# A change to a kernel

A Trainium2 kernel in raw Bass. Each change is traced through the code before it is run; then its result is given, and at the end why.

## The inputs

From the reference program:

~~~python
D_MODEL = 1024
BATCH = 1
SEQ = 1024
DEPTH = 1
D_MIX = 2 * D_MODEL
D_CONV = D_MIX // 2
D_LRU = D_MIX - D_CONV
CONV_GROUPS = 8
LRU_HEADS = 8
LRU_HEAD_DIM = D_LRU // LRU_HEADS
CONV_KERNEL = 31
SHORT_CONV = 4
LRU_C = 8.0
D_IN = 3 * D_CONV + 2 * D_LRU
EPS = 1e-6
GRID_W = 64
CTX_LEN = 256
N_MIXERS = 2
M_HEADS = 4
M_DV = D_MODEL // M_HEADS
M_DK = M_DV // 2
M_CHUNK = 128
M_PROJ = 2 * M_HEADS * M_DK + 2 * M_HEADS * M_DV + 4 * M_HEADS
F_GROUPS = 8
F_GROUP_DIM = D_MODEL // F_GROUPS
FFN_DIM = 2816
CONV_W = 3
_drawn_inputs = setup_inputs
def setup_inputs(seed=0):
    out = dict(first_inputs(seed))
    for name, value in second_inputs(seed + 1).items():
        if name != "x":
            out[name + "_2"] = value
    return out
def setup_inputs(seed=0):
    import zlib
    import numpy as np
    out = dict(_drawn_inputs(seed))
    spreads = {}
    factors = {'dw_b': 3.961,
     'cln_b': 6.651,
     'pw2_b': 3.675,
     'br': 8.0,
     'bi': 5.924,
     'ffn_conv_b_2': 7.823}
    for name, (base, spread) in spreads.items():
        noise = np.random.default_rng([zlib.crc32(name.encode()), seed]).standard_normal(out[name].shape)
        drawn = base * np.exp(spread * noise) if base else spread * noise
        out[name] = __import__('jax').numpy.asarray(drawn.astype(out[name].dtype))
    for name, factor in factors.items():
        out[name] = (out[name] * factor).astype(out[name].dtype)
    return out
~~~

## The kernel

This version passes the check below. Parts that the changes do not touch are left out, as marked.

~~~python
from contextlib import ExitStack
import concourse.bass as bass
from concourse import mybir
F32 = mybir.dt.float32
F32R = mybir.dt.float32r
ALU = mybir.AluOpType
ACT = mybir.ActivationFunctionType
ds = bass.ds
P = 128
EPS = 1e-6
BIG = 1e30
GRID = 64
def block_pair_kernel(nc, A, out):
    x, ctx = A["x"][0], A["ctx_2"][0]
    SEQ, D = x.shape
    CTX = ctx.shape[0]
    KD = D // P
    NT = SEQ // P
    NC = CTX // P
# ... lines 20 to 23 left out
    HEADS, DK, DV = 4, P, D // 4
    ALL = CTX + SEQ
    NCH = ALL // P
    HQ = HEADS * DK
    MP = A["m_in_w_2"].shape[2]
    GATE_ROW = MP - 4 * HEADS
# ... lines 30 to 32 left out
    VW = DV + 1
# ... lines 34 to 42 left out
    qkvo_d = dram("qkvo_d", [NCH, P, GATE_ROW // P, P])
# ... lines 44 to 76 left out
    with ExitStack() as ctxs:
# ... lines 78 to 93 left out
        for a, b, n in (("xsh", "w_ok", KD), ("xsl", "va_ok", KD), ("i_ok", "kw_ok", KD), ("r_ok", "t_ps", KD), ("th_ok", "e_ok", KD),
                        ("m2", "q2_ok", KD), ("mult_ok", "d_ok", KD), ("lx_sb", "s_ps", KD), ("ls_sb", "den_ps", KD), ("a_ok", "num_ps", KD),
# ... lines 96 to 112 left out
        def ev(name):
            name = shared.get(name, (name, 0))[0]
            if name not in sems:
                sems[name] = sem(name)
            return sems[name]
        BEGIN_AT_ONE = ("cs_free0", "cs_free1", "res_free0", "res_free1", "msum_ok", "xs_ok",
                        "lru_y", "v_ok", "cs_out", "proj_out0", "proj_out1", "h_out0", "h_out1",
                        "ffn_conv", "ffn_silu", "act_sb",
                        "cs_sb", "p_ok", "num_free", "act_out", "bx", "h_sb0", "h_sb1")
        def at(name, n):
            return ev(name), n + (1 if name in BEGIN_AT_ONE else shared.get(name, (name, 0))[1])
        with nc.sbuf_tensor("mod_tiles", [P, 2 * KD, SEQ], F32) as mod_t:
# ... lines 125 to 127 left out
        with nc.sbuf_tensor("ctx_memory", [P, 4 * SEQ], F32) as ctx_mem:
# ... lines 129 to 135 left out
        with nc.sbuf_tensor("combined_tokens", [P, 4, KD // 2, SEQ // 2], F32R) as CT:
# ... lines 137 to 163 left out
        rec_t = [sb(f"rec{d}", [P, HEADS]) for d in range(2)]
        PSA = ctxs.enter_context(nc.psum_tensor("PS", [P, 4 * SEQ], F32))
        PS = [PSA[:, SEQ * b:SEQ * (b + 1)] for b in range(4)]
# ... lines 167 to 196 left out
        ctx_t = SCR[:, VP + LP + 3 * SEQ:].rearrange("p (c d) -> p c d", c=NC)
# ... lines 198 to 205 left out
        H = [strips(mod_t[:, 0:KD, :], n) for n in range(4)] + [halves(ctx_mem[:, SEQ * n:SEQ * (n + 1)]) for n in range(4)]
        H_GATE = [strips(mod_t[:, KD:2 * KD, :], n) for n in range(4)] + [strips(B1, n) for n in range(4)]
        H_PS = (1, 0, 1, 2, 3, 2, 3, 2)
        def head(n, h):
            return H[n][:, h // 2, DV * (h % 2):DV * (h % 2 + 1)]
# ... lines 211 to 242 left out
        def bank_read(q):
            s, i = divmod(q, 7)
# ... lines 245 to 255 left out
        M = []
        for d, flat in enumerate((b1, b2)):
# ... lines 258 to 263 left out
            loaded = [("q", HQ, HEADS), ("k", HQ, HEADS), ("U", HQ, HEADS), ("M", HQ, HEADS), ("va", HEADS * VW, HEADS)]
# ... lines 265 to 267 left out
            for slot, (buf, off) in enumerate(((SCR, d * n_loaded), (flat, second_slot))):
                take(buf, off, *loaded)
                m["slots"].append({name: m[name] for name, _, _ in loaded} | {
                    "qk": buf[:, off:off + 2 * HQ].rearrange("p (k n) -> p k n", n=P),
# ... lines 272 to 277 left out
            assert take(flat, tail, ("kw", HQ, HEADS), ("p", HQ, HEADS)) <= KD * SEQ
            M.append(m)
        NCOL = 3 * 2 * HEADS
        COLS = b1[:, M[0]["cols"]:M[0]["cols"] + NCH * NCOL].rearrange("p (c n) -> p c n", n=NCOL)
        ECOL = b2[:, M[1]["cols"]:M[1]["cols"] + NCH * 4 * HEADS].rearrange("p (c n) -> p c n", n=4 * HEADS)
        ROWS = ctx_mem[0:NCOL, 0:ALL]
        def chunk_of(n, d):
            if isinstance(n, int):
                return n if d == 0 else (NC - 1 - n if n < NC else NC + NCH - 1 - n)
            return n if d == 0 else n * -1 + (NC + NCH - 1)
        def gate_col(cols, q, n, d):
            return cols[:, ds(chunk_of(n, d), 1), (2 * q + d) * HEADS:(2 * q + d + 1) * HEADS].rearrange("p a h -> p (a h)")
# ... lines 290 to 308 left out
            return 2 * j + 1
        def lx_unit(i):
            return 2 * KD + 3 * i
        def ls_unit(i):
            return 2 * KD + 3 * i + (1 if i < KD - 1 else 2)
        def cs_unit(i):
            return 2 * KD + 3 * i + (2 if i < KD - 1 else 1)
        G1 = Product(KD)
        G2, G3 = Product(KD), Product(KD)
        CX = Product(HQ // P, tiles=HQ // P + 1)
        Q_TILES, QK_TILES = HQ // P, 2 * HQ // P
        V_PASSES = [(blocks, half) for blocks in (range(0, NCH // 2), range(NCH // 2, NCH)) for half in range(2)]
        V_STEP = KD // 4
        V_UNITS = 4 * len(V_PASSES)
        V_BLOCKS = NCH // 2
        GxG, Gx = Product(1), Product(QK_TILES + V_UNITS + KD, tiles=QK_TILES + KD)
        O_UNIT = 1 + QK_TILES + V_UNITS
        PAIR = GxG.T % 2
        STORES = [(1 + QK_TILES + KD - n + 1) // 2 for n in range(2)]
        v_bias = T[2]
        v_stage = [b1[:, 2 * ALL + LATE * D + HALF * n:2 * ALL + LATE * D + HALF * (n + 1)] for n in range(3)]
        def proj_index(e):
            return e if e <= QK_TILES else e + V_UNITS
        def v_bank(n):
            b = (4 + n) % 8
            return part(PS[b // 2], b % 2)
        def v_weights(t):
            return t[:].rearrange("p k n -> p (k n)").rearrange("p (k n) -> p k n", k=V_STEP)
        def num_bank(h):
            return part(PS[2 + h // 2], h % 2)[:, 0:VW]
        DEN = PSA[:, 2 * SEQ:4 * SEQ].rearrange("p (h c) -> p h c", c=HALF)[:, :, DV:VW].rearrange("p h o -> p (h o)")
        G5 = Product(2 * KD)
        KT_BANK = G5.T % 2
# ... lines 342 to 347 stand in the diff
        down = [(k, min(KD, KF - k)) for k in range(0, KF, KD)]
        G7 = [Product(KD * (1 + (k + kc == KF))) for k, kc in down]
        LAST, LAST_KC, OUT_T = len(down) - 1, down[-1][1], (T[2], T[4])
        OUT_BANK = [3, 2, 3, G7[LAST].T % 2]
        Y_BANK = [3, G7[LAST].T % 2] * 2
        X_BANK = [(G7[LAST].T + 1) % 2, 2] * 2
        LATE_T = (T[1], T[5], T[6], T[0])
        IN_PSUM = {name: n + 1 for n, name in enumerate(("o0", "o1", "o2", "x0", "o3", "y0", "x1", "y1", "x2", "x3", "y2", "y3"))}
        IN_SBUF = {name: n + 1 for n, name in enumerate(("o0", "o1", "o2", "x0", "o3", "x1", "x2", "x3"))}
        def squared(t):
            return t + 1 if t < KD else 2 * t + 1 - KD
        LAST_UNIT = Product.unit
        def cols_of(w, k0, kc, c):
            return w[k0 * P:(k0 + kc) * P, :].rearrange("(k p) n -> p k n", p=P)[:, :, ds(c, P)]
        class Chain:
            def __init__(self, eng, name):
                self.eng, self.sem, self.base, self.i, self.n, self.k = eng, ev(name), 0, 0, 0, 0
            def loop(self, i, n):
                self.base, self.i, self.n, self.k = self.base + self.k, i, n, 0
            def done(self, times):
                assert self.k == self.n, (self.k, self.n)
                self.base, self.i, self.n, self.k = self.base + self.n * times, 0, 0, 0
            def sig(self, ins):
                self.k += 1
                ins.then_inc(self.sem, 1)
            def wait(self, back=0):
                self.eng.wait_ge(self.sem, self.i * self.n + (self.base + self.k - back))
            def link(self, ins):
                self.sig(ins)
                self.wait()
        def bc(a, n):
            return a.rearrange("p (h o) -> p h o", o=1).to_broadcast([a.shape[0], a.shape[1], n])
        def recurrence(eng, prepare, heads, readout=None):
            def pair(k, at4, seq, seq_next, more=True):
# ... lines 382 to 384 left out
                heads(k, at4 // 2, at4 % 2, seq)
            assert NC == 2 and NT % 2 == 0
# ... lines 387 to 395 left out
        def place_of(j, d):
            return ORDER.index(j if d == 0 else NT - 1 - j)
        def indices(k, slot, d):
            n, x = 2 * k + slot, 4 * k + (2 * slot + d)
            return n, x, n + -NC, x + -2 * NC
        block = ctxs.enter_context(nc.Block())
        @block.sync
        def _(sp):
# ... lines 404 to 424 left out
            def ada_load(n):
                if n >= 3:
                    sp.wait_ge(*at("ada_summed", early_sums(n - 2)))
                h, k = divmod(n, KD)
                w, c = (mod_w, 2 * D) if h == 0 else (ada_w, D * (h - 1))
                sp.dma_start(ada_t[n % 3], w[P * k:P * (k + 1), c:c + D]).then_inc(ev(f"ada_in{n % 3}"), 16)
            for t in range(2 * KD):
                k, c = t % KD, (D, 0)[t // KD]
                sp.dma_start(mod_t[:, t, :], mod_w[P * k:P * (k + 1), c:c + D]).then_inc(ev(f"mod_in{t // 2}"), 16)
# ... lines 434 to 493 left out
            def proj_unit(t, s):
                if QK_TILES < t < O_UNIT:
                    (_, half), u = V_PASSES[(t - QK_TILES - 1) // 4], (t - QK_TILES - 1) % 4
# ... lines 497 to 500 left out
                col0 = MP - P if t == 0 else (t - 1) * P if t <= QK_TILES else 2 * HQ + D + (t - O_UNIT) * P
                unit(GxG.U + t, (GxG.U + s) % 2, cols_of(m_in_w, 0, KD, col0))
            def proj_store(e, s):
                sp.wait_ge(*at("proj_sb", e + 1))
                row = e - 1 if e <= QK_TILES else e - 1 + KD
                dst, src = (gates_d, stage[s][P - 4 * HEADS:P, :]) if e == 0 else \
                    (qkvo_d[NC:NCH, :, row, :].rearrange("c p t -> p c t"), stage[s][:, CTX:ALL].rearrange("p (c t) -> p c t", t=P))
# ... lines 508 to 519 left out
            for c in range(NC):
                sp.dma_start(qkvo_d[c, :, Q_TILES:2 * Q_TILES, :], kctx[:, :, P * c:P * (c + 1)]).then_inc(ev("kctx_out"), 16)
# ... lines 522 to 534 left out
            sp.wait_ge(*at("x2_out", 16 * KD // 2))
            sp.wait_ge(*at("kctx_out", 16 * NC))
            sp.dma_start(RI[0:HEADS, :], gates_d[0:HEADS, :]).then_inc(ev("rows_in"), 16)
            sp.dma_start(UN[0][32:32 + HEADS, :], gates_d[2 * HEADS:3 * HEADS, :]).then_inc(ev("rows_in"), 16)
            sp.dma_start(v_bias, A["m_in_b_2"][0][2 * HQ:2 * HQ + D].rearrange("(o n) -> o n", o=1).to_broadcast([P, D])).then_inc(ev("v_bias_in"), 16)
            proj_store(1, 1)
            for t in range(2, 4):
                proj_store(t, t % 2)
            sp.wait_ge(*at("lf_sb", 1))
            sp.dma_start(lf_d.rearrange("h (a w) -> (h a) w", w=W), LS[:, 0, :]).then_inc(ev("lf_out"), 16)
            sp.wait_ge(*at("lf_out", 16))
            sp.dma_start(RF[0:HEADS, :], lf_d[0:HEADS, :]).then_inc(ev("rows_in"), 16)
            sp.dma_start(UN[1][32:32 + HEADS, :], lf_d[HEADS:2 * HEADS, :]).then_inc(ev("rows_in"), 16)
            for t in range(6, Q_TILES + 3):
                proj_unit(t, t % 2)
                proj_store(t - 2, t % 2)
            def rows_store():
                sp.wait_ge(*at("rows_sb", 1))
                for q, (f, b) in enumerate(zip(RQ, UN)):
                    for d, r in enumerate((f[0:HEADS, :], b[32:32 + HEADS, :])):
                        row = (2 * q + d) * HEADS
                        dst, src = (rows_d[row:row + HEADS, :], r) if q < 3 else \
                            (um_d[d][:, (q - 3) * HEADS:(q - 2) * HEADS, :].rearrange("c h t -> h c t"), r.rearrange("h (c t) -> h c t", t=P))
                        sp.dma_start(dst, src).then_inc(ev("rows_out"), 16)
            def late_load(n):
                if n == 0:
                    sp.wait_ge(*at("rows_out", 16 * 10))
                if n >= 4:
                    sp.wait_ge(*at("late_summed", n - 3))
                h, k = divmod(n, KD)
                sp.dma_start(late_t[n % 4], ada_w[P * k:P * (k + 1), D * (EARLY + h):D * (EARLY + h + 1)]).then_inc(ev(f"late_in{n % 4}"), 16)
            def chunk_load(n, d, slot, outputs=True):
                m = M[d]["slots"][slot]
# ... lines 568 to 574 stand in the diff
                if t != QK_TILES + 1:
                    proj_unit(t + 2, t % 2)
                if t == QK_TILES:
                    proj_unit(t + 3, (t + 1) % 2)
                if t <= QK_TILES:
                    proj_store(t, t % 2)
                elif t > QK_TILES + 4 and (t - QK_TILES - 1) % 4 == 0 and t <= O_UNIT:
                    v_store((t - QK_TILES - 5) // 4)
                if t >= O_UNIT:
                    proj_store(t - V_UNITS, t % 2)
                if t == QK_TILES:
                    rows_store()
                if t == O_UNIT + 1:
                    sp.wait_ge(*at("rows_out", 16 * 10))
                    for n in range(3):
                        sp.wait_ge(*at(f"v_out{n}", 16 * len(range(n, NCH * 2, 3))))
                    sp.dma_start(ROWS, rows_d[0:NCOL, :]).then_inc(ev("gate_rows_in"), 16)
                    for d in range(2):
                        chunk_load(0, d, 0, False)
                h = 2 * (t - QK_TILES - 2)
                for n in range(h, h + 2) if 0 <= h < LATE * KD else range(0):
                    late_load(n)
            def half_unit(t):
                unit(G5.U + t, (G5.U + t) % 2, cols_of(m_out_w, 0, KD, t % KD * P))
            def gate_load(n):
                sp.dma_start(by_block(H_GATE[n]), qkvo_d[NC + ORDER[n], :, GATE_ROW // P - KD:GATE_ROW // P, :].rearrange("p (a b) t -> p a b t", a=2)).then_inc(ev(f"o_in{n % 4}"), 16)
            for t in range(Gx.n - 1, Gx.n + 1):
                half_unit(t - Gx.n + 1)
                if t == Gx.n:
                    sp.wait_ge(*at("late_summed", LATE * KD))
                    sp.wait_ge(*at("late_ps", 1))
                    for d in range(2):
                        chunk_load(1, d, 1, False)
                proj_store(t - V_UNITS, t % 2)
            for s in range(2):
                sp.wait_ge(*at(f"proj_out{s}", 16 * len(range(s, QK_TILES + 1, 2))))
# ... lines 611 to 623 left out
            sp.wait_ge(*at("num_free", 2 * NT * HEADS))
# ... lines 625 to 695 left out
        def _(pool):
# ... lines 697 to 799 left out
            def q2(j, d, slot):
                m = M[d]["slots"][slot]
                pool.wait_ge(*at("w_ok", 2 * j + (2 * NC + d + 1)))
                pool.wait_ge(*at("dc_ps", HEADS * 2 * j + HEADS * (2 * NC + d - 1)))
                tt(M[d]["q2"], m["q"], m["U"], ALU.mult).then_inc(ev("q2_ok"), 1)
            def masked(j, d, slot):
                M_t = M[d]["slots"][slot]["M"]
                pool.wait_ge(*at(f"chunk_in{d}{slot}", 48 * ((j + NC) // 2) + 48))
                tt(M_t, M_t, mask[d][:].rearrange("p (o t) -> p o t", o=1).to_broadcast([P, HEADS, P]), ALU.add).then_inc(ev("d_ok"), 1)
            def read_norm(n):
                pool.wait_ge(*at(f"h_rec{n // 2}", 1))
                t, q = H[n].rearrange("p a (b e) -> p a b e", b=2), slice(HEADS * n, HEADS * (n + 1))
                tt(t, t, small[:, 5, q].rearrange("p (a b e) -> p a b e", a=2, e=1).to_broadcast([P, 2, 2, DV]), ALU.mult).then_inc(ev("hn_ok"), 1)
            READ_AT = {NT + 5: (0,), NT + 6: (1,), NT + 7: (2, 3)}
            pool.wait_ge(*at("proj_out0", 16 * STORES[0]))
            for y in range(2 * NT):
                j, d = divmod(y, 2)
# ... lines 817 to 871 left out
            for q in range(LAST_Q):
                q_low(q)
                s, i = divmod(q, 7)
# ... lines 875 to 901 left out
        def _(act):
            step = Chain(act, "act_step")
            f = nc.scalar.activation
            def high(U, slot, kc=KD):
                act.wait_ge(landed[slot], U // 2 * 16 + 16)
                act.wait_ge(unit_used, U + 1)
                f(wh[slot][:, 0:kc, :], raw[slot][:, 0:kc, :], ACT.Copy).then_inc(hi_done, 1)
            def high_at(base, i, kc=KD):
                act.wait_ge(landed[base % 2], 16 * i + 16 * (base // 2 + 1))
                act.wait_ge(unit_used, 2 * i + (base + 1))
                f(wh[base % 2][:, 0:kc, :], raw[base % 2][:, 0:kc, :], ACT.Copy).then_inc(hi_done, 1)
# ... lines 913 to 933 left out
            for c in range(NT + NC):
# ... lines 935 to 942 left out
            f(small[:, 1, 0:NT + NC], small[:, 0, 0:NT + NC], ACT.Sqrt, scale=1.0 / D, bias=eps[:]).then_inc(ev("rms"), 1)
# ... lines 944 to 947 left out
            f(lam4[:, 1, :], lam4[:, 0, :], ACT.Exp, scale=-1.0).then_inc(ev("lam_e"), 1)
            act.wait_ge(*at("diag", 1))
            for c in range(NC):
                step.sig(f(ctx_t[:, c, :], ctx_t[:, c, :], ACT.Copy, scale=small[:, 2, NT + c:NT + c + 1]))
# ... lines 952 to 954 left out
            for c in range(NC):
                step.sig(f(SCR[:, VP:VP + 2 * SEQ].rearrange("p (k t) -> p k t", k=KD)[:, :, c * P:(c + 1) * P],
                           PS[c][:].rearrange("p (k t) -> p k t", k=KD), ACT.Copy))
# ... lines 958 to 968 left out
            def hi(U):
                act.wait_ge(landed[U % 2], 16 * (U // 2 + 1))
                act.wait_ge(unit_used, U + 1)
                f(wh[U % 2][:], raw[U % 2][:], ACT.Copy).then_inc(hi_done, 1)
            def gates_high(i):
# ... lines 974 to 976 left out
                f(g_wh, g_raw, ACT.Copy).then_inc(ev("g_high"), 1)
# ... lines 978 to 981 left out
            def lx_evac(i):
# ... lines 983 to 985 left out
                f(lxpad[:, SHORT - 1:SHORT - 1 + SEQ], PS[1][:], ACT.Copy).then_inc(ev("lx_sb"), 1)
                act.wait_ge(*at("lx_sb", i + 1))
                act.sem_inc(taken[1], 1)
            def side_mult(j, m):
# ... lines 990 to 992 left out
                f(side_tmp[m % 2][:, 0:SEQ - d], B1[:, j, 0:SEQ - d], ACT.Copy, scale=PJ[:, j, TAPS - 1 - d:TAPS - d]).then_inc(ev("side_tmp"), 1)
            def side_init(j):
# ... lines 995 to 998 left out
                f(side_t[j][:, 0:d], bias.to_broadcast([P, d]), ACT.Copy).then_inc(ev("side_init"), 1)
                f(side_t[j][:, d:SEQ], B1[:, j, 0:SEQ - d], ACT.Identity, scale=PJ[:, j, TAPS - 1 - d:TAPS - d], bias=bias).then_inc(ev("side_init"), 1)
            act.wait_ge(*at("xl_L1", KD))
            for j in range(KD):
# ... lines 1003 to 1013 left out
                f(vc_t, PS[0][:], ACT.Copy).then_inc(ev("vc_ok"), 1)
# ... lines 1015 to 1028 left out
            def xs_high(i):
                act.wait_ge(*at("xs_ok", i + 1))
                f(xsH, xs_t, ACT.Copy).then_inc(ev("xsh"), 1)
# ... lines 1032 to 1039 left out
            def lru_high(k):
# ... lines 1041 to 1046 left out
                f(XH[:, k, :], lru_out[k], ACT.Copy).then_inc(ev("xh_G1"), 1)
            for i in range(KD):
# ... lines 1049 to 1067 left out
                f(th_t, r_t, ACT.Tanh, scale=pj(i, 5)).then_inc(ev("th_raw"), 1)
                f(a_t, r_t, ACT.Exp, scale=pj(i, 4)).then_inc(ev("a_ok"), 1)
# ... lines 1070 to 1072 left out
                f(r_t, r_t, ACT.Copy, bias=1.0).then_inc(ev("th_ok"), 1)
# ... lines 1074 to 1090 left out
            def g1_evac(t):
# ... lines 1092 to 1094 left out
                f(B2[:, t, :], PS[b][:], ACT.Copy).then_inc(taken[b], 1)
# ... lines 1096 to 1113 left out
            for k in range(KD):
# ... lines 1115 to 1119 left out
                step.link(f(T[2 + k % 2], B1[:, k, :], ACT.Silu, scale=pcol("cln_g", k), bias=pcol("cln_b", k)))
                x_used(G1, "x_used_G1", k)
                f(XH[:, k, :], T[2 + k % 2], ACT.Copy).then_inc(ev("xh_G2"), 1)
            tiles(G2, None)
            for k in range(KD):
# ... lines 1125 to 1128 left out
                f(XH[:, k, :], B1[:, k, :], ACT.Copy).then_inc(ev("xh_G3"), 1)
# ... lines 1130 to 1139 left out
            for k in range(KD):
                f(XCH[:, k, :], cn[:, k, :], ACT.Identity, scale=SC[:, 4, k:k + 1], bias=ADA[:, k, 1:2]).then_inc(ev("xh_c"), 1)
# ... lines 1142 to 1145 left out
            for t in range(CX.n):
                b = (CX.T + t) % 2
                act.wait_ge(unit_used, CX.U + t + 3)
                f(kctx[:, t, :], PS[b][:, 0:CTX], ACT.Identity, bias=pcol("m_in_b", Q_TILES + t)).then_inc(ev("kctx_sb"), 1)
# ... lines 1150 to 1162 left out
            def proj(e, bias, ctx=False, fn=ACT.Identity, scale=None):
                s = e % 2
                b = (PAIR + s) % 2
                act.wait_ge(unit_used, proj_index(e) + (GxG.U + 3))
                act.wait_ge(*at(f"proj_out{s}", 8 * e - 8 * s))
                if ctx:
                    step.sig(f(stage[s][:, 0:CTX], PS[2 + s][:, 0:CTX], fn, bias=bias))
                step.sig(f(stage[s][:, CTX:ALL], PS[b][:], fn, bias=bias))
                step.wait()
                act.sem_inc(taken[b], 1)
                if scale is not None:
                    step.link(f(stage[s][:, CTX:ALL], stage[s][:, CTX:ALL], ACT.Copy, scale=scale))
                act.sem_inc(ev("proj_sb"), 1)
            def context_weights(n, d):
                U = M[d]["slots"][n]["U"]
                act.wait_ge(*at(f"chunk_in{d}{n}", 48))
                f(U, U, ACT.Exp).then_inc(ev("w_ok"), 1)
            high_at(GxG.U + 2, 0)
            proj(0, pcol("gate_b"), True)
            for t in range(1, QK_TILES + 1):
                if t >= 2:
                    high_at(GxG.U + t + 1, 0)
                proj(t, pcol("m_in_b", t - 1))
                if t == 3:
                    act.wait_ge(*at("f_in", 32))
                    step.link(f(LS[:, 1, :], LS[:, 0, :], ACT.Abs))
                    f(LS[:, 1, :], LS[:, 1, :], ACT.Exp, scale=-1.0).then_inc(ev("f_e"), 1)
            for t in range(QK_TILES + 1, O_UNIT):
                high_at(GxG.U + t + 1, 0)
            for k in range(KD):
                if k == KD - 2:
                    act.wait_ge(*at("cols_sb", 1))
                    f(ECOL, COLS[:, :, 2 * HEADS:NCOL], ACT.Exp).then_inc(ev("ecol"), 1)
                    for d in range(2):
                        context_weights(0, d)
                high_at(GxG.U + O_UNIT + k + 1, 0)
                proj(QK_TILES + 1 + k, pcol("m_in_b", QK_TILES + KD + k), False, ACT.Sigmoid, pcol("m_norm_g_2", k))
            def weights(k, slot, d, seq):
                if not seq:
                    return
                m = M[d]["slots"][slot]
                n, x, j, y = indices(k, slot, d)
                act.wait_ge(*at(f"chunk_in{d}{slot}", 48 * k + 48))
                f(m["U"], m["U"], ACT.Exp).then_inc(ev("w_ok"), 1)
                act.wait_ge(*at("d_ok", y + 1))
                for h in range(HEADS):
                    ins = f(m["M"][:, h, :], m["M"][:, h, :], ACT.Exp, scale=-1.0, bias=gate_col(COLS, 0, n, d)[:, h:h + 1])
# ... lines 1210 to 1224 stand in the diff
                    p = slice(h * DV, (h + 1) * DV)
                    ins = f(T[6][:, p], head(n, h), ACT.Square, accum_out=small[:, 3, HEADS * (n % 4) + h:HEADS * (n % 4) + h + 1])
                step.link(ins)
            def read_root(n):
                q = slice(HEADS * (n % 4), HEADS * (n % 4 + 2))
                if n >= 4:
                    act.wait_ge(*at("hn_ok", n - 2))
                f(small[:, 4, q], small[:, 3, q], ACT.Sqrt, scale=1.0 / DV, bias=eps[:]).then_inc(ev("hrms"), 2)
            def read_high(n):
                act.wait_ge(*at("yT_ok", n + 1))
                if n == 4:
                    act.wait_ge(*at("xl_r", 4))
                f(columns(XH, n), by_block(H[n]), ACT.Copy).then_inc(ev("xh_r"), 1)
            def readout(w):
                if w >= 1:
                    read_ssq(w - 1)
                if w in (2, 4):
                    read_root(w - 2)
                if w == 6:
                    read_high(0)
                if w == 7:
                    for n in range(1, 4):
                        read_high(n)
            for d in range(2):
                context_weights(1, d)
            recurrence(act, weights, heads, readout=readout)
            def y_evac(t):
                high_at(G5.U + 2 + t, 0)
                b, h = (G5.T + t) % 2, t // KD
                act.wait_ge(unit_used, G5.U + t + 3)
                if t == KD:
                    act.wait_ge(*at("yT_ok", NT))
                f(part(B1[:, t % KD, :], h), part(PS[b], h), ACT.Copy).then_inc(ev("y_sb"), 1)
# ... lines 1258 to 1318 left out
            def q_high(q):
                s, i = divmod(q, 7)
# ... lines 1321 to 1328 left out
                f(ring(wh, q), weights_of(i), ACT.Copy).then_inc(ev("q_hi"), 1)
            def tok_high(i, k):
# ... lines 1331 to 1336 left out
                if i in (2, 3):
                    ins = f(dst, t, ACT.Copy)
# ... lines 1339 to 1341 left out
            def first_gate(p):
# ... lines 1343 to 1346 left out
                f(T[0], PS[b][:], ACT.Copy).then_inc(ev("g_sb"), 1)
                f(T[1], PS[b][:], ACT.Identity, scale=pcol("ffn_conv_w", c + KF), bias=pcol("ffn_conv_b_2", c)).then_inc(ev("g_sb"), 1)
# ... lines 1349 to 1355 left out
            def gate_centre(s, h):
# ... lines 1357 to 1359 left out
                f(part(T[1], h), part(T[0], h), ACT.Identity, scale=pcol("ffn_conv_w", s + KF), bias=pcol("ffn_conv_b_2", s)).then_inc(ev("gc_ok"), 1)
            def pair_copy(s):
# ... lines 1362 to 1364 left out
                f(US[:], bank_of(7 * s), ACT.Copy).then_inc(ev("pair_copy"), 1)
# ... lines 1366 to 1372 left out
            def down_high(g, first, end):
                for k in range(first, end):
# ... lines 1375 to 1383 left out
                    f(XH[:, k, :], act_tile(n), ACT.Copy).then_inc(ev("xh_G7"), 1)
# ... lines 1385 to 1431 left out
            def fin_copy(n):
# ... lines 1433 to 1435 left out
                f(OUT_T[n % 2], PS[OUT_BANK[n]][:], ACT.Copy).then_inc(ev("fin_sb"), 1)
            for g, (k0, kc) in enumerate(down):
# ... lines 1438 to 1446 left out
                else:
                    for t in range(2 * KD):
# ... lines 1449 to 1452 left out
                        row = part(B1[:, t % KD, :], t // KD)
                        f(part(T[3], t // KD), row, ACT.Square).then_inc(ev("zsq_ok"), 1)
                        if t >= KD:
                            f(row, row, ACT.Copy, scale=SC[:, 8, t - KD:t - KD + 1]).then_inc(ev("zsq_ok"), 1)
# ... lines 1457 to 1461 left out
            def residual_copy(n):
                act.wait_ge(*at("out_ps", IN_PSUM[f"x{n}"]))
                f(LATE_T[n], PS[X_BANK[n]][:], ACT.Copy).then_inc(ev("fin_sb"), 1)
# ... lines 1465 to 1472 left out
        def _(pe):
# ... lines 1474 to 1490 left out
            def tile(U, slot, ps, tk, nth, kc=KD, X=(XH, XL), n=SEQ, **kw):
                pe.wait_ge(lo_done, U + 3)
                pe.wait_ge(tk, nth + 1)
                product(ps, slot, kc, X, n, **kw).then_inc(unit_used, 1)
# ... lines 1495 to 1513 left out
            def tiles(g, opened=True, **kw):
                with pe.Fori(1 if opened else 0, g.n // 2) as i:
                    for s in range(2):
                        b = (g.T + s) % 2
                        tile(2 * i + (g.U + s), (g.U + s) % 2, PS[b], taken[b], i + (g.T + s) // 2, **kw)
            def group(g, ready=None, before=0, release=None, kc=KD, opened=False):
                def nth_tile(t, i, **kw):
                    b = (g.T + t) % 2
                    tile(2 * i + (g.U + t), (g.U + t) % 2, PS[b], taken[b], i + (g.T + t) // 2, kc, **kw)
# ... lines 1523 to 1568 left out
            def scale_tile(k):
                pe.wait_ge(*at(f"mod_in{k // 2}", 32))
                scale_columns(mod_t[:, k, :], CA[:, k, 0:1])
# ... lines 1572 to 1581 left out
            for c in range(NC):
# ... lines 1583 to 1626 left out
            def l1_tile(U, b, nth, **kw):
                tile(U, U % 2, PS[b], taken[b], nth, **kw)
# ... lines 1629 to 1690 left out
            def proj_tile(e, **kw):
                U, b = GxG.U + proj_index(e), (GxG.T + e) % 2
                if e in (QK_TILES + 1, QK_TILES + 2):
                    pe.wait_ge(*at("v_sb", 14 + 2 * b))
                tile(U, U % 2, PS[b], taken[b], (GxG.T + e) // 2, **kw)
            for e in range(2, QK_TILES + 1):
                proj_tile(e)
            def v_block(n, c, U, u):
                if u == 0:
                    if n >= 8:
                        pe.wait_ge(*at("v_sb", n - 7))
                    elif n >= 4:
                        b = n // 2 - 2
                        last = GxG.T + QK_TILES - (GxG.T + QK_TILES - b) % 2
                        pe.wait_ge(taken[b], last // 2 + 2)
            def v_pass(p, blocks):
                for u in range(4):
                    U = GxG.U + QK_TILES + 1 + 4 * p + u
                    pe.wait_ge(lo_done, U + 3)
                    W_H, W_L = v_weights(wh[U % 2]), v_weights(wl[U % 2])
                    for kk in range(V_STEP):
                        k = V_STEP * u + kk
                        for i, c in enumerate(blocks):
                            if k == 0:
                                v_block(V_BLOCKS * p + i, c, U, u)
                            X_H, X_L, t0 = (XCH, XCL, P * c) if c < NC else (XH, XL, P * (c - NC))
                            for m, (X, W) in enumerate(((X_H, W_H), (X_H, W_L), (X_L, W_H))):
                                last = mm(v_bank(V_BLOCKS * p + i), X[:, k, t0:t0 + P], W[:, kk, :], start=(k == 0 and m == 0), stop=(k == KD - 1 and m == 2))
                            if k == KD - 1 and i < V_BLOCKS - 1:
                                last.then_inc(ev("v_ps"), 1)
                    last.then_inc(unit_used, 1)
            for p, (blocks, _) in enumerate(V_PASSES):
                v_pass(p, blocks)
            def late_column(first, step_n):
                if step_n < LATE * KD // 2:
                    c = first + step_n
                    ins = mm(LATE_PS[:, c:c + 1], late_acc[:, c * P:(c + 1) * P], ones[:], start=True, stop=True)
                    if c == LATE * KD - 1:
                        ins.then_inc(ev("late_ps"), 1)
            for e in range(QK_TILES + 1, QK_TILES + KD - 3):
                proj_tile(e)
            pe.wait_ge(*at("late_summed", LATE * KD))
            proj_tile(QK_TILES + KD - 3, narrow=lambda n: late_column(0, n))
            proj_tile(QK_TILES + KD - 2, narrow=lambda n: late_column(LATE * KD // 2, n))
            pe.wait_ge(*at("gate_rows_in", 16))
            for c in range(NCH):
                last = nc.tensor.transpose(PS[3][:, NCOL * c:NCOL * (c + 1)], ROWS[:, P * c:P * (c + 1)], ident[0:NCOL, 0:NCOL])
            last.then_inc(ev("cols_ps"), 1)
            for e in range(QK_TILES + KD - 1, QK_TILES + KD + 1):
                proj_tile(e)
            def bank_taken(b):
                pe.wait_ge(taken[b], (G5.T + 1 - b) // 2 + 1)
            def scores(k, slot, d, seq):
                m = M[d]["slots"][slot]
                n, x, j, y = indices(k, slot, d)
                pe.wait_ge(*at(f"chunk_in{d}{slot}", 48 * k + 48))
# ... lines 1747 to 1761 stand in the diff
            def heads(k, slot, d, seq):
                m, w = M[d]["slots"][slot], M[d]
                n, x, j, y = indices(k, slot, d)
                final = is_final(x)
                def outputs(h):
                    if y:
                        pe.wait_ge(*at("num_free", HEADS * (y - 1) + h + 1))
                    mm(num_bank(h), w["p"][:, h, :], m["va"][:, h, :], start=True, stop=False)
                    mm(num_bank(h), w["q2"][:, h, :], w["C"][:, h, :], start=False, stop=True).then_inc(ev("num_ps"), 1)
                def update(h):
                    seen = HEADS * x + (h - 1 if h else -1)
                    if seen > 0:
                        pe.wait_ge(*at("c_ok", seen))
                    if x == 0 and h == 1:
                        bank_taken(1 - KT_BANK)
                    mm(DC[h % 2], w["kw"][:, h, :], m["va"][:, h, :], start=True, stop=True).then_inc(ev("dc_ps"), 1)
                if x == 0:
                    pe.wait_ge(*at("rec_zero", 1))
                if seq:
                    pe.wait_ge(*at("p_ok", y + 1))
                    pe.wait_ge(*at("q2_ok", y + 1))
                    pe.wait_ge(*at("c_ok", HEADS * (x - 1)))
                    for h in range(2):
                        outputs(h)
                if not final:
                    pe.wait_ge(*at("kw_ok", x + 1))
                for h in range(2):
                    if not final:
                        update(h)
                    if seq:
                        outputs(h + 2)
                if not final:
                    for h in range(2, HEADS):
                        update(h)
            def read_transposes(n):
                b = H_PS[n]
                pe.wait_ge(*at("hn_ok", n + 1))
                if n == 0:
                    pe.wait_ge(*at("kw_ok", 2 * NCH - 2))
                    pe.wait_ge(*at("c_ok", HEADS * (2 * NCH - 2)))
                elif n == 1:
                    pe.wait_ge(*at("p_ok", 2 * NT))
                elif n == 2:
                    pe.wait_ge(*at("yT_ok", 1))
                elif n in (3, 4):
                    pe.wait_ge(*at("num_free", 2 * NT * HEADS))
# ... lines 1808 to 1815 left out
            recurrence(pe, scores, heads, readout=readout)
# ... lines 1817 to 2004 left out
        def _(dve):
# ... lines 2006 to 2023 left out
            def diagonals(dst, n, event):
                step.link(V.reciprocal(small[:, 2, 0:n], small[:, 1, 0:n]))
                step.link(V.tensor_scalar(small[:, 3, 0:NT], small[:, 2, 0:NT], float(D), None, ALU.mult))
                V.tensor_tensor(dst.rearrange("p (c t) -> p c t", t=P), ident[:].rearrange("p (o t) -> p o t", o=1).to_broadcast([P, NT, P]),
                                bc(small[:, 3, 0:NT], P), ALU.mult).then_inc(ev(event), 1)
            BY_DVE = [[k for k in range(KD) if q or k not in BY_PE] for q in range(2)]
            def mod_sum(q, n):
# ... lines 2031 to 2033 left out
                if n == 0:
                    ins = V.tensor_scalar(o, mod_t[:, t, :], CA[:, k, 0:1], None, ALU.mult)
                else:
                    ins = V.scalar_tensor_tensor(out=o, in0=mod_t[:, t, :], scalar=CA[:, k, 0:1], in1=o, op0=ALU.mult, op1=ALU.add)
# ... lines 2038 to 2047 left out
            diagonals(T[3], NT + NC, "diag")
# ... lines 2049 to 2280 left out
            def g3(t, s, i, ps, tk):
                row = B2[:, ds(t, 1), :].rearrange("p a t -> p (a t)")
                step.link(V.tensor_tensor(T[2], ps[:], row, ALU.add))
                dve.sem_inc(tk, 1)
                dve.wait_ge(*at(f"res_in{s}", 16 * i + 16))
                stt(out=row, in0=T[2], scalar=SC[:, 1, :][:, ds(t, 1)], in1=T[s], op0=ALU.mult, op1=ALU.add).then_inc(ev("x1_ok"), 1)
# ... lines 2287 to 2314 left out
            for dst, q, event in ((T[6], 1, "n1_diag"), (T[3], 0, "n1_diag1")):
                V.tensor_tensor(dst.rearrange("p (c t) -> p c t", t=P), ident[:].rearrange("p (o t) -> p o t", o=1).to_broadcast([P, NT, P]),
                                bc(small[:, 3, NT * q:NT * (q + 1)], P), ALU.mult).then_inc(ev(event), 1)
# ... lines 2318 to 2359 left out
            step.link(V.tensor_tensor(by_chunk(RZ), bc(mprev[:], P), by_chunk(RM), ALU.subtract))
# ... lines 2361 to 2363 left out
            def late_sums(first, end):
                for n in range(first, end):
                    h, k = divmod(n, KD)
# ... lines 2367 to 2369 left out
            def v_evac(p):
                half = V_PASSES[p][1]
                for n in range(V_BLOCKS * p, V_BLOCKS * (p + 1)):
                    i = n - V_BLOCKS * p
                    if i < V_BLOCKS - 1:
                        dve.wait_ge(*at("v_ps", (V_BLOCKS - 1) * p + i + 1))
                    else:
                        dve.wait_ge(unit_used, GxG.U + QK_TILES + 4 * (p + 1) + 3)
                    if n >= 3:
                        dve.wait_ge(*at(f"v_out{n % 3}", 16 * (n // 3)))
                    V.tensor_tensor(v_stage[n % 3], v_bank(n), part(v_bias, half), ALU.add).then_inc(ev("v_sb"), 1)
            dve.wait_ge(*at("rows_out", 16 * 10))
            dve.wait_ge(*at("v_bias_in", 16))
            late_sums(0, 4)
            for p in range(len(V_PASSES)):
                v_evac(p)
                late_sums(4 + 8 * p, min(12 + 8 * p, LATE * KD))
            dve.wait_ge(*at("late_ps", 1))
            step.link(V.tensor_tensor(ADA[:, ready:6 * KD, 0], LATE_PS, pvec("ada_b_2", 6 * KD)[:, ready:6 * KD], ALU.add))
            step.link(V.tensor_tensor(SC[:, 6, :], ADA[:, 2 * KD:3 * KD, 0], pvec("post_mix_g_2", KD), ALU.mult))
            step.link(stt(out=SC[:, 7, :], in0=ADA[:, 4 * KD:5 * KD, 0], scalar=1.0, in1=pvec("pre_ffn_g_2", KD), op0=ALU.add, op1=ALU.mult))
            step.link(V.tensor_tensor(SC[:, 8, :], ADA[:, 5 * KD:6 * KD, 0], pvec("post_ffn_g_2", KD), ALU.mult))
            dve.wait_ge(*at("rows_out", 16 * 10))
            dve.wait_ge(*at("cols_ps", 1))
            V.tensor_copy(COLS, PS[3][:, 0:NCH * NCOL].rearrange("p (c n) -> p c n", n=NCOL)).then_inc(ev("cols_sb"), 1)
            for d in range(2):
                step.link(V.memset(M[d]["C"], 0.0))
                for m in M[d]["slots"]:
                    step.link(V.memset(m["va"][:, :, DV:VW], 1.0))
            dve.sem_inc(ev("rec_zero"), 1)
            dve.wait_ge(*at("cols_sb", 1))
            dve.wait_ge(*at("ecol", 1))
            step.link(V.tensor_scalar(ECOL[:, :, 0:2 * HEADS], ECOL[:, :, 0:2 * HEADS], float(DK) ** 0.5, None, ALU.mult))
# ... lines 2403 to 2415 stand in the diff
                last = P - 1 if d == 0 else 0
                def update(h):
                    dve.wait_ge(*at("dc_ps", HEADS * x + (h + 1)))
                    C = M[d]["C"][:, h, :]
                    stt(out=C, in0=C, scalar=M[d]["slots"][slot]["U"][:, h, last:last + 1], in1=DC[h % 2],
                        op0=ALU.mult, op1=ALU.add).then_inc(ev("c_ok"), 1)
                if not final:
                    dve.wait_ge(*at("w_ok", x + 1))
                    for h in range(2):
                        update(h)
                if seq:
                    dve.wait_ge(*at("num_ps", HEADS * (y + 1)))
                    if y >= 2:
                        dve.wait_ge(*at("num_free", HEADS * (y - 1)))
                    r = rec_t[d][:]
                    step.link(stt(out=r, in0=DEN, scalar=-1.0, in1=gate_col(ECOL, 0, n, d), op0=ALU.mult, op1=ALU.max))
                    step.link(V.tensor_tensor(r, DEN, r, ALU.max))
                    V.reciprocal(r, r).then_inc(ev("rec_ok"), 1)
                if not final:
                    for h in range(2, HEADS):
                        update(h)
                if add:
                    q = place_of(j, d)
                    dve.wait_ge(*at("num_free", NT * HEADS))
                    dve.wait_ge(*at("rec_ok", y + 1))
                    for h in range(HEADS):
                        stt(out=head(q, h), in0=num_bank(h)[:, 0:DV], scalar=rec_t[d][:, h:h + 1], in1=head(q, h),
                            op0=ALU.mult, op1=ALU.add).then_inc(ev("num_free"), 1)
                if not final:
                    dve.wait_ge(*at("c_ok", HEADS * x + HEADS))
                    dve.sem_inc(ev(f"chunk_free{d}"), 1)
                if add:
                    dve.wait_ge(*at("num_free", HEADS * (y + 1)))
# ... lines 2449 to 2453 left out
            def read_norm(n):
# ... lines 2455 to 2460 left out
                V.tensor_tensor(t, t, small[:, 5, q].rearrange("p (a b e) -> p a b e", a=2, e=1).to_broadcast([P, 2, 2, DV]), ALU.mult).then_inc(ev("hn_ok"), 1)
# ... lines 2462 to 2598 left out
            for g, (k0, kc) in enumerate(down):
                def down_evac(t, s, i, ps, tk, g=g):
                    row = B1[:, ds(t, 1), :].rearrange("p a t -> p (a t)")
                    ins = V.tensor_copy(row, ps[:]) if g == 0 else V.tensor_tensor(row, ps[:], row, ALU.add)
# ... lines 2603 to 2613 left out
            def last_evac(t):
                b, h = (G7[LAST].T + t) % 2, t // KD
                dve.wait_ge(unit_used, G7[LAST].U + t + 3)
                row = part(B1[:, t % KD, :], h)
                V.tensor_tensor(row, part(PS[b], h), row, ALU.add).then_inc(ev("z_ok"), 1)
                dve.wait_ge(*at("z_ok", LAST * KD + t + 1))
                dve.sem_inc(taken[b], 1)
            def final(k, c, n):
                row, scaled = B1[:, k, c:c + n], part(PS[3], k % 2)
                step.link(stt(out=scaled, in0=row, scalar=SC[:, 8, k:k + 1], in1=PS[2][:, HALF + c % HALF:HALF + c % HALF + n], op0=ALU.mult, op1=ALU.mult))
                V.tensor_tensor(row, scaled, B2[:, k, c:c + n], ALU.add).then_inc(ev("fin_ok"), 1)
# ... lines 2625 to 2662 left out
~~~

## The check

Each version is built for the chip and then run in the instruction-level simulator with its race detector on. The run must end, and the outputs must be finite and agree with the reference within bounds. A version can fail by a data race, a semaphore race, a deadlock, NaN or inf, wrong values, a read of memory that it has not written, or a refusal by the build. The simulator fills memory that was never written with NaN and refuses most reads of bytes that still belong to an earlier tile.

## Change 1, to the kernel above

~~~diff
--- before.py
+++ after.py
@@ -342,6 +342,19 @@
         assert KT_BANK == H_PS[0]
         KT, QK = PS[KT_BANK][:, 0:HQ], PS[1 - KT_BANK][:, 0:HQ]
         DC = [PS[b][:, HALF:HALF + VW] for b in (KT_BANK, 1 - KT_BANK)]
+        def chunk_at(j, d):
+            return j if d == 0 else NT - 1 - j
+        def met_before(j):
+            return j >= NT // 2
+        def kept(first_row, c):
+            row, n = first_row + (0 if c >= NT // 2 else KD // 2), max(c, NT - 1 - c) - NT // 2
+            return mod_t[:, row:row + KD // 2, P * n:P * (n + 1)]
+        def kept_scores(c):
+            return kept(0, c)
+        def kept_keys(c):
+            return kept(KD, c)
+        def keys_kept(y):
+            return max(y - 1, 0)
         G6 = Product(4, units=8, tiles=2)
         PAIRS, HK = KF - 2, KD // 2
         LAST_Q = 7 * PAIRS
@@ -568,7 +581,9 @@
                 if n >= 2:
                     sp.wait_ge(*at(f"chunk_free{d}", n - 1))
                 c = chunk_of(n, d)
-                sp.dma_start(m["qk" if outputs else "k"], qkvo_d[c, :, 0 if outputs else Q_TILES:QK_TILES, :]).then_inc(ev(f"chunk_in{d}{slot}"), 16)
+                again = n - NC >= NT // 2
+                name, r0, r1 = ("q", 0, Q_TILES) if again else ("qk", 0, QK_TILES) if outputs else ("k", Q_TILES, QK_TILES)
+                sp.dma_start(m[name], qkvo_d[c, :, r0:r1, :]).then_inc(ev(f"chunk_in{d}{slot}"), 16)
                 sp.dma_start(m["va"][:, :, 0:DV], v_d[c].rearrange("p (h e) -> p h e", h=HEADS)).then_inc(ev(f"chunk_in{d}{slot}"), 16)
                 sp.dma_start(m["UM"], um_d[d, c].rearrange("(o h) t -> o h t", o=1).to_broadcast([P, 2 * HEADS, P])).then_inc(ev(f"chunk_in{d}{slot}"), 16)
             for t in range(Q_TILES + 1, Gx.n - 1):
@@ -1210,15 +1225,22 @@
                 ins.then_inc(ev("e_ok"), 1)
                 if y == 4:
                     second(G5)
+            def keep(y):
+                j, d = divmod(y, 2)
+                c = chunk_at(j, d)
+                if j:
+                    act.wait_ge(*at("t_ps", 2 * NC + y + 1))
+                    f(kept_keys(c), KT.rearrange("p (h n) -> p h n", h=HEADS), ACT.Copy).then_inc(ev("keys_kept"), 1)
+                act.wait_ge(*at("s_ps", y + 1))
+                f(kept_scores(c), QK.rearrange("p (h n) -> p h n", h=HEADS), ACT.Copy).then_inc(ev("scores_kept"), 1)
             def heads(k, slot, d, seq):
-                if not seq:
-                    return
                 n, x, j, y = indices(k, slot, d)
-                if j >= NT // 2:
-                    return
-                act.wait_ge(*at("rec_ok", y + 1))
-                for h in range(HEADS):
-                    f(head(place_of(j, d), h), num_bank(h)[:, 0:DV], ACT.Copy, scale=rec_t[d][:, h:h + 1]).then_inc(ev("num_free"), 1)
+                if seq and not met_before(j):
+                    act.wait_ge(*at("rec_ok", y + 1))
+                    for h in range(HEADS):
+                        f(head(place_of(j, d), h), num_bank(h)[:, 0:DV], ACT.Copy, scale=rec_t[d][:, h:h + 1]).then_inc(ev("num_free"), 1)
+                if -1 <= y < NT - 1:
+                    keep(y + 1)
             def read_ssq(n):
                 act.wait_ge(*at("hs_ok", n + 1))
                 for h in range(HEADS):
@@ -1747,15 +1769,20 @@
                 if x == 0:
                     pe.wait_ge(*at("cols_sb", 1))
                     bank_taken(KT_BANK)
+                if seq and met_before(j):
+                    return
                 if not is_final(x):
                     if x:
                         pe.wait_ge(*at("kw_ok", x))
+                    if seq and y >= 3:
+                        pe.wait_ge(*at("keys_kept", keys_kept(y - 1)))
                     for h in range(HEADS):
                         last = nc.tensor.transpose(KT[:, h * P:(h + 1) * P], m["k"][:, h, :], ident[:])
                     last.then_inc(ev("t_ps"), 1)
                 if seq:
                     if y:
                         pe.wait_ge(*at("p_ok", y))
+                        pe.wait_ge(*at("scores_kept", y))
                     for h in range(HEADS):
                         last = mm(QK[:, h * P:(h + 1) * P], m["k"][:, h, :], m["q"][:, h, :], start=True, stop=True)
                     last.then_inc(ev("s_ps"), 1)
@@ -2403,13 +2430,24 @@
             def weigh(k, slot, d, seq):
                 m, w = M[d]["slots"][slot], M[d]
                 n, x, j, y = indices(k, slot, d)
+                again, c = seq and met_before(j), chunk_at(j, d)
                 if not is_final(x):
-                    dve.wait_ge(*at("t_ps", x + 1))
-                    V.tensor_tensor(w["kw"], KT.rearrange("p (h n) -> p h n", h=HEADS), bc(gate_col(ECOL, 1, n, d), P), ALU.mult).then_inc(ev("kw_ok"), 1)
+                    if again:
+                        dve.wait_ge(*at("keys_kept", NT - 2))
+                        keys = kept_keys(c)
+                    else:
+                        dve.wait_ge(*at("t_ps", x + 1))
+                        keys = KT.rearrange("p (h n) -> p h n", h=HEADS)
+                    V.tensor_tensor(w["kw"], keys, bc(gate_col(ECOL, 1, n, d), P), ALU.mult).then_inc(ev("kw_ok"), 1)
                 if seq:
-                    dve.wait_ge(*at("s_ps", y + 1))
+                    if again:
+                        dve.wait_ge(*at("scores_kept", NT))
+                        scores = kept_scores(c)
+                    else:
+                        dve.wait_ge(*at("s_ps", y + 1))
+                        scores = QK.rearrange("p (h n) -> p h n", h=HEADS)
                     dve.wait_ge(*at("e_ok", y + 1))
-                    V.tensor_tensor(w["p"], QK.rearrange("p (h n) -> p h n", h=HEADS), m["M"], ALU.mult).then_inc(ev("p_ok"), 1)
+                    V.tensor_tensor(w["p"], scores, m["M"], ALU.mult).then_inc(ev("p_ok"), 1)
             def heads(k, slot, d, seq):
                 n, x, j, y = indices(k, slot, d)
                 final, add = is_final(x), seq and j >= NT // 2
~~~

### Trace

1. Hunks in order.
- Helpers: `chunk_at`, `met_before`, `kept`, `kept_scores` (rows 0..7 of `mod_t`), `kept_keys` (rows 8..15), `keys_kept`.
- SP `chunk_load`: loads only `"q"` when `n - NC >= NT // 2`; still three DMAs on `chunk_in{d}{slot}`.
- ACT: new `keep(y)` copies PSUM `KT` and `QK` into `mod_t`, waiting on `t_ps` and `s_ps`, incrementing `keys_kept` and `scores_kept`; `heads` is restructured and calls `keep(y + 1)`.
- PE `scores`: returns early for j ≥ 4; new waits on `keys_kept` and `scores_kept`.
- DVE `weigh`: for j ≥ 4 reads the kept copies instead of `KT` and `QK`.

2. Numbers. D = SEQ = 1024, KD = 8, NT = 8, NC = 2, NCH = 10, HEADS = 4, HQ = 512. From `indices`: n = 2k + slot, x = 2n + d, j = n − 2, y = x − 4 = 2j + d. `KT` is columns 0:512 of `PS[KT_BANK]`, and `KT_BANK == H_PS[0]` = 1. `PS[b]` is 1024 fp32 wide, two banks of 2 KiB. So `KT` is bank 2, `QK` is bank 0, and `DC` uses banks 3 and 1. `num_bank` uses banks 4..7.

3. Which calls of `keep` occur. The condition `-1 <= y < NT - 1` gives y = −1..6, so `keep(0)`..`keep(7)`. y = −1 is the context step x = 3, now reachable because the `if not seq: return` is gone. Chunks kept: keep(0) c=0, keep(1) c=7, keep(2) c=1, keep(3) c=6, up to keep(6) c=3 and keep(7) c=4. `scores_kept` ends at 8 = NT. Keys are copied only `if j`, for y = 2..7, so `keys_kept` ends at 6 = NT − 2. Both totals match the DVE waits. The skipped keys belong to c = 0 and c = 7, which are needed again only at j = 7 (x = 18, 19). The passing constant `kw_ok, 2 * NCH - 2` = 18 says those two steps do no key weighting.

4. Placement in `mod_t`. Is a kept copy overwritten by `head` before it is read? Take the scores: c = 4..7 use rows 0..3, columns 128·(c−4); c = 3..0 use rows 4..7, columns 128·(3−c). All kept data therefore sits in columns 0:512. `H[0..3]` are `strips(mod_t[:, 0:KD, :], n)` and `H_GATE[0..3]` are strips of rows 8..15. The definitions of `strips`, `ORDER` and the point at which `gate_load` runs are left out, so the overlap cannot be settled here.

5. Deadlock test on PE and ACT. PE `scores` at y waits for `scores_kept >= y`, which is keep(y−1). That call is issued in ACT `heads(y−2)`, after `rec_ok >= y−1` and the `num_free` copies. It needs `s_ps >= y` from `scores(y−1)`, which PE issued earlier. For y = 3, `keys_kept(2)` = 1 is the key copy in keep(2), and for y = 7, `keys_kept(6)` = 5 is keep(6). For keep(2) the wait is `t_ps >= 4+2+1 = 7`, the transposes of x = 6, as required. Keep(y+1) in `heads(y)` needs PE to have run `scores(y+1)` without ACT's later work. The visible line of `pair` is `heads(k, at4 // 2, at4 % 2, seq)`, and the order against `prepare` is left out. PE `heads(y)` needs `p_ok`, hence `e_ok >= y+1` from ACT `weights(y)`, which precedes ACT `heads(y)`. No cycle appears in the printed waits.

6. PE overwriting `KT` and `QK`. The transposes at y wait for `kw_ok >= x` (the DVE reader) and `keys_kept` (the ACT reader). The matmuls into `QK` wait for `p_ok >= y` and `scores_kept >= y`. Both readers of the previous contents are finished before each write. After j = 3, PE no longer writes these regions in `scores`. This hazard is closed.

7. Two readers of `QK` at once. Does anything order ACT's new read of bank 0 against DVE's read of bank 0? ACT: `act.wait_ge(*at("s_ps", y + 1))`, then the copy from `QK`. DVE in `weigh` with `again` false: `dve.wait_ge(*at("s_ps", y + 1))`, `e_ok >= y+1`, then `V.tensor_tensor(w["p"], scores, m["M"], ALU.mult)` from `QK`.
- y = 0: ACT keep(0) is issued in `heads` at y = −1, where `seq` is false, so its only wait is `s_ps >= 1`. DVE waits for `s_ps >= 1` and `e_ok >= 1`.
- If `weights(0)` comes before keep(0) on ACT, `e_ok` is raised first. Both engines are then released by the same `s_ps` increment and nothing orders them.
- If keep(0) comes first, `e_ok` follows it on the in-order ACT queue, and the score reads at y = 0 would be ordered. The left-out `pair` lines decide between the two, so the key reads are tested next.

8. Two readers of `KT` at once, y = 2 (x = 6). ACT: `t_ps >= 7`, then the copy from `KT`. DVE: `dve.wait_ge(*at("t_ps", x + 1))` = 7, then the multiply from `KT`. The `e_ok` wait comes after this instruction, not before it.
- Can ACT's copy be forced after DVE's read? ACT's last wait before it is `rec_ok >= 2`, from DVE `heads(1)`. This orders the reads only if DVE issues `weigh(2)` before `heads(1)`. In that case the VectorE queue is FIFO and `rec_ok` follows linked instructions, so the pair is ordered for y ≥ 1 on both banks.
- In that order, prepare(y+1) precedes heads(y) on every engine, because `recurrence` is shared. So ACT issues `weights(0)` before `heads(−1)`, which is the unordered case of step 7: keep(0) has no `rec_ok` wait, since `seq` is false at y = −1.
- In the other order, heads(1) precedes `weigh(2)`. `rec_ok >= 2` then says nothing about DVE's read of `KT`. DVE waits on no `keys_kept` value either, so both reads hang on `t_ps >= 7` alone.

Either order of the hidden loop leaves one ACT read and one DVE read of the same bank, all 128 partitions, with no wait between them.

9. Is a pair of reads a fault? The Trainium skill, page "PSUM — Partial Sum Buffer", states that two different engines on the same bank and quadrant at once raise `PSUM_COLLISION`. It includes a ScalarE read with a VectorE read, and says colliding readers mostly get wrong data. This is raw Bass, so only the written waits separate the engines. The fault stands.

10. Remaining places. The ACT copy reads fp32 PSUM and writes fp32 SBUF, `[128, 4, 128]` on both sides, which is legal. `m["q"]` is among the `loaded` names, shape `[P, 4, 128]`, matching `qkvo_d[c, :, 0:4, :]`. The count of 48 per load is unchanged. `m["k"]` is not read once `scores` returns early. Scores and transposed keys depend on the chunk only, not on d, so reuse is sound in value. The DVE waits for 6 and 8 cover all kept writes. The two new semaphores are a small addition.

11. Weighing. The unordered ACT and DVE reads of a PSUM bank exist in either order: bank 0 at y = 0, or bank 2 at y = 2. They come early in the recurrence, before any possible overlap in `mod_t` from step 4 could show. The forecast is a PSUM bank conflict reported as a data race.

Verdict before the run: it fails with a data race (chance of passing: 30 in 100).

### Result

The version failed with a data race.

~~~text
PsumBankConflict: PSUM bank conflict (core 0): DVE READ(PS) and the earlier Activation READ(PS) both use PSUM bank 0, partitions 0-31, and nothing orders them: the earlier instruction is Activation instruction #404 and engine DVE is only synchronized with Activation instructions through #403.
Prior Instruction I-3547 : ACT Activation wait:S[lx_sb_then_s_ps]>=9 out=[dt.float32@mod_tiles_set+4480:[[16384, 128], [1024, 4], [1, 128]]] in=[dt.float32@PS_set:[[4096, 128], [1, 512]], 0, 1, 0] func=ActivationFunctionType.Copy  update:S[scores_kept]++1
Current Instruction I-16060 : DVE TensorTensor wait:S[th_ok_then_e_ok]>=9 out=[dt.float32@B1_set+7416:[[8192, 128], [1, 512]]] in=[dt.float32@PS_set:[[4096, 128], [1, 512]], dt.float32@SCR_set+1536:[[7204, 128], [1, 512]]] op=AluOpType.mult  update:S[p_ok]++1
~~~

## Trying a fix

Step 7 found it, in the case where `weights(0)` comes first: instruction #404 is the score copy of `keep(0)` (offset 4480, row 4, column 384, c = 0), while #403 is as far as DVE's `e_ok` wait reaches; both engines read `QK`, bank 0, unordered.

~~~diff
--- before.py
+++ after.py
@@ -1229,4 +1229,5 @@
                 j, d = divmod(y, 2)
                 c = chunk_at(j, d)
+                act.wait_ge(*at("p_ok", y + 1))
                 if j:
                     act.wait_ge(*at("t_ps", 2 * NC + y + 1))
~~~

`p_ok >= y + 1` puts ACT's copies after DVE's read of `QK`, and after its earlier read of `KT` on the same in-order queue. DVE needs `e_ok >= y + 1`, which ACT raises before `keep(y)`, so no cycle appears; a wait on the DVE side would deadlock from y = 1 through `rec_ok`. The counts stay unchanged. The main risk is the placement in `mod_t`, which rests on the left-out `strips` and gate loads and could show next. Chance of passing: 77 in 100.

The patched version passed the check.

The run confirms that `p_ok >= y + 1` orders ACT's copies after DVE's reads; the patched version was not run on a chip. The patch cures the fault and keeps the whole change. The key copy also waits for DVE's score multiply, where `kw_ok` would do. For y ≥ 1 the lines of `pair` that put ACT's `e_ok` before `keep(y)` are left out, but the pass bears that order out: in the other order the new wait would deadlock. The forecast's deadlock for a wait on the DVE side also rests on those lines, and no run shows it.

## Why change 1 failed

The rule stands in the Trainium skill, "PSUM — Partial Sum Buffer": two engines must not use one bank and quadrant at once, even when both only read. On a chip an overlap raises `PSUM_COLLISION` and readers mostly get wrong data (not run). Before the change DVE's `weigh` was the only reader of these scores and keys, so its waits on PE and PE's waits on it were enough.

The trace in hindsight. Step 7 decided it, and step 9 gave the rule. Steps 5, 7 and 8 depended on the left-out lines of `pair`; step 8 covered both orders. The message settles the order at y = 0: `weights(0)` comes before `heads` at y = −1. The `KT` conflict at y = 2 belonged to the other order, and no run shows it. Step 3 inferred from the constant 18 that the last two steps weight no keys. Step 4's doubt about overlap in `mod_t` is answered in the simulator only: the patched version keeps the same placement.

To carry over. When a raw Bass change adds an access by a second engine to a PSUM bank and quadrant that another engine already uses, even read against read, check that the waits put one access after the other's completion, directly or through other waits. A shared wait on the producer alone leaves two reads unordered. Check the first trip separately, where a guard such as `seq` can skip a wait.
